# A change to a kernel

A Trainium2 kernel in raw Bass. Each change is traced through the code before it is run; then its result is given, and at the end why.

## The inputs

From the reference program:

~~~python
D_MODEL = 2048
BATCH = 1
SEQ = 512
DEPTH = 1
DEC_BATCH = 1
DEC_SEQ = 32
PAST_LEN = 128
CHUNK = 64
EPS = 1e-6
NEG = -1e30
GLA_HEADS = 4
GLA_DK = D_MODEL // 2 // GLA_HEADS
GLA_DV = D_MODEL // GLA_HEADS
GLA_GATE_RANK = 16
GLA_TAU = 16.0
SWA_HEADS = 16
SWA_KV_HEADS = 4
SWA_GROUP = SWA_HEADS // SWA_KV_HEADS
SWA_HEAD_DIM = 64
SWA_WINDOW = 128
SWA_BACK_CHUNKS = SWA_WINDOW // CHUNK
N_MEM = 256
MEM_HEADS = 4
MEM_HEAD_DIM = 256
REL_BUCKETS = 32
REL_MAX_DIST = 128
PEER_HEADS = 8
PEER_N_KEYS = 128
PEER_N_EXPERTS = PEER_N_KEYS * PEER_N_KEYS
PEER_QDIM = 256
PEER_TOPK = 16
PEER_BLOCK = 128
IN_SIZES = (GLA_HEADS * GLA_DK, GLA_HEADS * GLA_DK, GLA_HEADS * GLA_DV, GLA_HEADS * GLA_DV, GLA_GATE_RANK,
            SWA_HEADS * SWA_HEAD_DIM, SWA_KV_HEADS * SWA_HEAD_DIM, SWA_KV_HEADS * SWA_HEAD_DIM,
            MEM_HEADS * MEM_HEAD_DIM, 3 * D_MODEL)
IN_TOTAL = sum(IN_SIZES)
kernel_name = 'hybrid_stream_gla_swa_mem_peer'
~~~

The reference program's inputs, by name, type and shape:

~~~text
x_prompt: float32 [1, 512, 2048]
x_sample: float32 [1, 32, 2048]
mem_prompt: float32 [1, 256, 2048]
cache_mem_k: float32 [1, 1, 256, 4, 256]
cache_mem_v: float32 [1, 1, 256, 4, 256]
cache_swa_k: float32 [1, 1, 128, 4, 64]
cache_swa_v: float32 [1, 1, 128, 4, 64]
state_gla: float32 [1, 1, 4, 256, 512]
g_mix: float32 [1, 2048]
w_in: float32 [1, 2048, 14864]
w_gla_a2: float32 [1, 16, 1024]
b_gla_a: float32 [1, 1024]
g_gla_o: float32 [1, 512]
w_gla_o: float32 [1, 2048, 2048]
swa_sinks: float32 [1, 16]
w_swa_o: float32 [1, 1024, 2048]
g_mem: float32 [1, 2048]
w_mem_kv: float32 [1, 2048, 2048]
w_mem_o: float32 [1, 1024, 2048]
w_out: float32 [1, 2048, 2048]
rel_table: float32 [32, 16]
g_ffn: float32 [1, 2048]
w_peer_q: float32 [1, 2048, 2048]
g_peer_q: float32 [1, 256]
peer_keys: float32 [1, 8, 2, 128, 128]
peer_u: float32 [1, 16384, 2048]
peer_v: float32 [1, 16384, 2048]
g_final: float32 [2048]
~~~

## The kernel

This version passes the check below. Parts that the changes do not touch are left out, as marked.

~~~python
import math
from contextlib import ExitStack
import numpy as np
import concourse.bass as bass
from concourse import mybir
F32 = mybir.dt.float32
F32R = mybir.dt.float32r
U32 = mybir.dt.uint32
ALU = mybir.AluOpType
ACT = mybir.ActivationFunctionType
AX_X = mybir.AxisListType.X
P = 128
D_MODEL = 2048
KD = D_MODEL // P
SEQ, DEC_SEQ = 512, 32
T = SEQ + DEC_SEQ
HALF = T // 2
HALVES = ((0, HALF), (HALF, HALF))
N_MEM = 256
# ... lines 20 to 23 left out
GLA_HEADS, GLA_DK, GLA_DV, GLA_RANK, GLA_TAU = 4, 256, 512, 16, 16.0
SWA_HEADS, SWA_KV, SWA_GROUP, SWA_HD, SWA_WINDOW = 16, 4, 4, 64, 128
BAND = SWA_WINDOW + CHUNK
MEM_HEADS, MEM_HD = 4, 256
REL_BUCKETS, REL_MAX_DIST = 32, 128
PEER_HEADS, N_KEYS, PEER_HD, TOPK = 8, 128, 256, 16
PIECE_K = 8
PIECE = PIECE_K * P
RING = 4
# ... lines 33 to 37 left out
TD = 416
SPARSE = T - TD
SLOTS = PEER_HEADS * TOPK
VSET = 4
N_SETS = N_KEYS // VSET
SET_PIECES = VSET * KD // PIECE_K
# ... lines 44 to 47 left out
PIECES_UP = N_KEYS * 2
# ... lines 49 to 55 left out
AT_UP = AT_PQ + PIECES_SQUARE
AT_DOWN = AT_UP + PIECES_UP
# ... lines 58 to 80 left out
G_MIX, G_MEM, G_FFN, G_FINAL, G_GLA, G_PEER, G_ALL = 0, 16, 32, 48, 64, 68, 70
# ... lines 82 to 84 left out
        self.first = list(ahead)
# ... lines 86 to 119 left out
class Core:
    def __init__(self, nc, ctx, io):
        self.nc, self.io = nc, io
        self.ps = ctx.enter_context(nc.psum_tensor("ps", [P, 8, 512], F32))
# ... lines 124 to 127 left out
        self.gain = ctx.enter_context(nc.sbuf_tensor("gain_sb", [P, G_ALL], F32))
# ... lines 129 to 140 left out
        self.ones = self.const[:, C_ONES:C_ONES + P]
        self.eps = self.const[:, C_EPS:C_EPS + 1]
    def sem(self, name):
        return self.ctx.enter_context(self.nc.semaphore(name))
# ... lines 145 to 187 left out
    def use_piece(self, pe, slot, i, blocks, first_k=0, frees=True):
        pe.wait_ge(self.split_done, i + 1)
        held(pe)
        for kk, (accs, his, los, first, last, *more) in enumerate(blocks, first_k):
            before, done = more or (None, None)
            if before and needed(before[1]):
                pe.wait_ge(before[0], before[1])
                held(pe)
            at = self.halves_at(slot)
            hi = self.whi[:, at, kk * P:(kk + 1) * P]
            lo = self.wlo[:, at, kk * P:(kk + 1) * P]
            for acc, x in zip(accs, his):
                pe.matmul(acc, hi, x, start=first, stop=False)
            for acc, x in zip(accs, los):
                pe.matmul(acc, hi, x, start=False, stop=False)
            for acc, x in zip(accs, his):
                mm = pe.matmul(acc, lo, x, start=False, stop=last)
            if done:
                mm.then_inc(done, 1)
        if frees:
            mm.then_inc(self.piece_used, 1)
    def acc(self, buf, halves=HALVES):
        return [self.ps[:, 2 * buf + h, 0:n] for h, (_, n) in enumerate(halves)]
    def acc_view(self, buf, rows=P):
        return self.ps[0:rows, 2 * buf:2 * buf + 2, 0:HALF]
def halves_of(x):
    return x.rearrange("p (h t) -> p h t", h=2)
def parts(x, k, halves=HALVES):
    return [x[:, k, t0:t0 + n] for t0, n in halves]
class Norm:
    def __init__(self, core, ctx, name, x, n_chunks, n, gain_at, hi, lo, bank, x_ready, x_value=16):
        nc = core.nc
        sb = lambda s, shape: ctx.enter_context(nc.sbuf_tensor(f"{name}_{s}", shape, F32))
        self.core, self.x, self.n_chunks, self.n, self.gain_at = core, x, n_chunks, n, gain_at
        self.hi, self.lo = hi, lo
        self.sq, self.std, self.rstd = sb("sq", [P, 2, n]), sb("std", [P, n]), sb("rstd", [P, n])
# ... lines 224 to 226 left out
        self.sq_ready, self.sq_used = core.sem(f"{name}_sq_ready"), core.sem(f"{name}_sq_used")
        self.std_ready, self.rstd_ready = core.sem(f"{name}_std_ready"), core.sem(f"{name}_rstd_ready")
        self.scaled = core.sem(f"{name}_scaled")
# ... lines 230 to 232 left out
        self.sum = [core.ps[:, bank + j, 0:h] for j in range(2)]
        self.sum_view = core.ps[:, bank:bank + 2, 0:h]
        self.halves = ((0, h), (h, h))
# ... lines 236 to 240 left out
    def square(self, act, k):
        act.wait_ge(self.x_ready, self.x_value(k))
        if needed(k - 1):
            act.wait_ge(self.sq_used, k - 1)
        act.activation(self.sq[:, k % 2, :], self.x[:, k, :], ACT.Square).then_inc(self.sq_ready, 1)
    def root(self, act):
        act.wait_ge(self.sq_used, self.n_chunks)
        act.activation(self.std[:, :].rearrange("p (h t) -> p h t", h=2), self.sum_view, ACT.Sqrt,
                       bias=self.core.eps, scale=1.0 / (self.n_chunks * P)).then_inc(self.std_ready, 1)
# ... lines 250 to 256 left out
    def add_square(self, pe, k, slot, first, last):
        pe.wait_ge(self.sq_ready, k + 1)
        held(pe)
        for out, (t0, n) in zip(self.sum, self.halves):
            mm = pe.matmul(out, self.core.ones, self.sq[:, slot, t0:t0 + n], start=first, stop=last)
        mm.then_inc(self.sq_used, 1)
# ... lines 263 to 265 left out
    def invert(self, dve):
        dve.wait_ge(self.std_ready, 1)
        dve.reciprocal(self.rstd[:, :], self.std[:, :]).then_inc(self.rstd_ready, 1)
    def scale(self, dve, out=None):
        dve.wait_ge(self.rstd_ready, 1)
        g = lambda k: self.core.gain[:, self.gain_at + k:self.gain_at + k + 1]
        def rest(k):
            dve.wait_ge(self.hi_ready, k + 1)
            dve.tensor_tensor(self.lo[:, k, :], self.tmp[:, k % 2, :], self.hi[:, k, :].bitcast(F32),
                              ALU.subtract).then_inc(self.lo_ready, 1)
        for k in range(self.n_chunks):
            if self.four_ready and k % 4 == 0:
                dve.wait_ge(self.four_ready[k // 4], 16)
            if out is None:
                if needed(k - 1):
                    dve.wait_ge(self.lo_ready, k - 1)
            if out is not None:
                dve.scalar_tensor_tensor(out[:, k, :], self.x[:, k, :], g(k), self.rstd[:, :], ALU.mult,
                                         ALU.mult).then_inc(self.scaled, 1)
                continue
            dve.scalar_tensor_tensor(self.tmp[:, k % 2, :], self.x[:, k, :], g(k), self.rstd[:, :],
                                     ALU.mult, ALU.mult).then_inc(self.scaled, 1)
            if k:
                rest(k - 1)
        if out is None:
            rest(self.n_chunks - 1)
class Beside:
    def __init__(self, core, name, hi, lo, at, func, to, pieces=2):
        self.core, self.hi, self.lo, self.at, self.func, self.to = core, hi, lo, at, func, to
        self.pieces = pieces
        self.ready, self.stored = core.sem(f"{name}_ready"), core.sem(f"{name}_stored")
    def stage(self, ctx, name):
        self.out = ctx.enter_context(self.core.nc.sbuf_tensor(f"{name}_beside", [P, T], F32, side="right"))
    def piece(self, pe, n, phase, piece, lo_ready=None, acc=3, after=None):
        after = n if after is None else after
# ... lines 301 to 303 left out
        before = lambda k: (lo_ready[0], lo_ready[1] + k // lo_ready[2] + 1) if lo_ready else None
# ... lines 305 to 311 left out
        piece = k0 // PIECE_K
# ... lines 313 to 320 left out
        for piece in range(self.pieces):
# ... lines 322 to 332 left out
def stage_memory_kv(core, h_hi, h_lo, kv, kv_stored):
    nc, io = core.nc, core.io
    FOUR, SQUARES, X_SUM, X_SCALE, POOL_FIRST = 4, 3, 6, 7, RING
    with ExitStack() as ctx:
# ... lines 337 to 339 left out
        squares, std, rstd = sb("squares", [P, N_MEM]), sb("std", [P, N_MEM]), sb("rstd", [P, N_MEM])
# ... lines 341 to 343 left out
        tmp_ready, hi_ready, lo_ready, sq_ready = sem("tmp_ready"), sem("hi_ready"), sem("lo_ready"), sem("sq_ready")
        sq_added, sum_ready, std_ready, rstd_ready = sem("sq_added"), sem("sum_ready"), sem("std_ready"), sem("rstd_ready")
# ... lines 346 to 353 left out
        added = total = core.ps[:, 6, 0:N_MEM]
        sq = lambda k: x[:, k, :]
# ... lines 356 to 362 left out
        def _(sp):
            part = lambda n: slice(FOUR * n, FOUR * n + FOUR)
# ... lines 365 to 400 left out
        def _(act):
# ... lines 402 to 419 left out
            for b in range(MEM_BLOCKS):
                for piece in range(2):
# ... lines 422 to 428 left out
                    if piece == 0:
                        for k in x_squares_of(b):
                            square_x(k)
                        if b == X_SCALE:
                            act.wait_ge(sum_ready, 2)
                            act.activation(halves_of(x_std[:, :]), x_total, ACT.Sqrt, bias=core.eps,
                                           scale=1.0 / D_MODEL).then_inc(std_ready, 1)
# ... lines 436 to 440 left out
                if b == 0:
                    act.wait_ge(core.const_loaded, 16)
                    act.wait_ge(sum_ready, 1)
                    act.activation(std[:, :], total, ACT.Sqrt, bias=core.eps,
                                   scale=1.0 / D_MODEL).then_inc(std_ready, 1)
# ... lines 446 to 448 left out
        def _(dve):
# ... lines 450 to 460 left out
            def add(k, total, square, result, ready, done):
# ... lines 462 to 498 left out
class Winograd:
# ... lines 500 to 510 left out
        self.core, self.hi, self.lo, self.stage, self.at = core, hi, lo, stage, at
# ... lines 512 to 516 left out
        self.copied, self.added = sem("copied"), sem("added")
# ... lines 518 to 545 left out
        first, rest = slice(0, HALF), slice(HALF, T)
# ... lines 547 to 602 left out
        first, rest = slice(0, HALF), slice(HALF, T)
# ... lines 604 to 631 left out
    def result(self, dve, name, n, stored):
        first, rest = slice(0, HALF), slice(HALF, T)
        m0, m1 = 2 * (n % 2), 2 * (n % 2) + 1
        part = lambda m, t: self.stage[:, m, t]
        bank = lambda p: self.core.ps[:, p, 0:HALF]
        to, a, p, after = {
            "u2": (part(m0, rest), part(m0, first), 4, None), "u3": (part(m1, first), part(m0, rest), 0, "u2"),
            "u4": (part(m0, rest), part(m0, rest), 1, "u3"), "c22": (part(m1, rest), part(m1, first), 1, "u3"),
            "c21": (part(m1, first), part(m1, first), 2, "c22"), "c11": (part(m0, first), part(m0, first), 5, "u2"),
            "c12": (part(m0, rest), part(m0, rest), 6, "u4")}[name]
# ... lines 642 to 751 left out
        core.shift = 7 * PAIRS - 4 * PAIRS
def stage_gla(core, later, rows_out, second):
    nc, io = core.nc, core.io
    KC, VC = GLA_DK // P, GLA_DV // P
    NP = SEQ // P
    PAIRS = [(n * P, P) for n in range(NP)] + [(SEQ, DEC_SEQ)]
    ps, ident = core.ps, core.ident
    with ExitStack() as ctx:
        sb = lambda name, shape: ctx.enter_context(nc.sbuf_tensor(f"gla_sb_{name}", shape, F32))
        a_low, a2, bias = second.a_low, second.a2, second.bias
# ... lines 762 to 777 left out
        ssq, std, inv = sb("ssq", [P, NP + 1]), sb("std", [P, NP + 1]), sb("inv", [P, NP + 1])
        silu, o_tok = r, v_tok
        squares = z_min
# ... lines 781 to 787 left out
        GROUP, GROUPS = second.GROUP, len(second.loaded)
# ... lines 789 to 796 left out
        blocks = [f"{b}" for b in range(NP)]
# ... lines 798 to 824 left out
        def _(sp):
# ... lines 826 to 852 left out
            def pieces(h):
# ... lines 854 to 992 left out
        def _(act):
# ... lines 994 to 996 left out
            def head(h):
# ... lines 998 to 1002 left out
                for c in range(KC):
                    if c:
                        act.wait_ge(dve_s.sem, dve_s.at("min1", h))
                    act.activation(halves_of(z_abs[:, c, :]), core.acc_view(c), ACT.Abs,
                                   bias=bias[:, c:c + 1]).then_inc(*act_s.did(f"abs{c}"))
# ... lines 1008 to 1044 left out
                for b, (t0, w) in enumerate(PAIRS):
# ... lines 1046 to 1050 left out
                    act.wait_ge(act_s.sem, act_s.at(name_of("sq", b), h))
                    held(act)
                    act.activation(std[0:w, b:b + 1], ssq[0:w, b:b + 1], ACT.Sqrt, bias=core.eps[0:w],
                                   scale=1.0 / GLA_DV).then_inc(*act_s.did(name_of("std", b)))
                    act.wait_ge(dve_s.sem, dve_s.at(name_of("inv", b), h))
                    held(act)
                    act.activation(o_tok[0:w, b, :], o, ACT.Copy,
                                   scale=inv[0:w, b:b + 1]).then_inc(*act_s.did(name_of("o", b)))
# ... lines 1059 to 1080 left out
        def _(dve):
            def head(h):
# ... lines 1083 to 1183 left out
                for c in range(VC):
                    gain = core.gain[:, G_GLA + c:G_GLA + c + 1]
                    dve.scalar_tensor_tensor(out[:, c, SEQ:T], ps[:, 5, c * DEC_SEQ:(c + 1) * DEC_SEQ], gain,
                                             silu[:, c, SEQ:T], ALU.mult, ALU.mult)
                    last = dve.scalar_tensor_tensor(out[:, c, 0:SEQ], ps[:, c, 0:SEQ], gain,
                                                    silu[:, c, 0:SEQ], ALU.mult, ALU.mult)
                last.then_inc(*dve_s.did("out"))
            def invert(b, h):
                w = PAIRS[b][1]
                dve.wait_ge(act_s.sem, act_s.at(name_of("std", b), h))
                held(dve)
                dve.reciprocal(inv[0:w, b:b + 1], std[0:w, b:b + 1]).then_inc(*dve_s.did(name_of("inv", b)))
# ... lines 1196 to 1223 left out
def stage_swa(core, later, rows_out, memory_head):
    nc, io = core.nc, core.io
    ps, ident = core.ps, core.ident
    NB = len(BLOCKS)
    N_REL = BAND + CHUNK - 1
    with ExitStack() as ctx:
        sb = lambda name, shape: ctx.enter_context(nc.sbuf_tensor(f"swa_sb_{name}", shape, F32))
        table, buckets = sb("table", [REL_BUCKETS, SWA_HEADS]), sb("buckets", [REL_BUCKETS, N_REL])
        rows = sb("rows", [SWA_HEADS, N_REL])
        bias = sb("bias", [P, SWA_KV * 2, BAND])
# ... lines 1234 to 1331 left out
        def _(pe):
# ... lines 1333 to 1369 left out
            def weighted(u, g):
# ... lines 1371 to 1375 left out
                for pair in range(2):
                    for j, w in enumerate(widths):
                        if u == N_CHUNKS and j == 0:
                            values = cache_v[g % 2]
                        else:
                            tile = max(u - 2, 0) if j == 0 else u
                            values = v_tok[0:w, tile:tile + 2, :]
# ... lines 1383 to 1529 left out
def stage_memory(core, later, rows_out, side, first):
    nc, io = core.nc, core.io
    ps, ident = core.ps, core.ident
    TILES = [(t0, P) for t0 in range(0, SEQ, P)] + [(SEQ, DEC_SEQ)]
    NT, KC, MC = len(TILES), MEM_HD // P, N_MEM // P
    SIDE_AT = 2
    with ExitStack() as ctx:
# ... lines 1537 to 1562 left out
        scale = MEM_HD ** -0.5
# ... lines 1564 to 1593 left out
        def _(pe):
# ... lines 1595 to 1614 left out
            def weighted(u, h):
# ... lines 1616 to 1620 left out
                values = v_tok if u < NT - 1 else cache_v[h % 2]
# ... lines 1622 to 1654 left out
        def _(act):
            def exps(u, h):
# ... lines 1657 to 1661 left out
                act.activation(p[0:n, u % 2, :], ps[0:n, u % 2, 0:N_MEM], ACT.Exp,
                                         bias=neg_max[0:n, u % 2:u % 2 + 1], scale=scale,
# ... lines 1664 to 1736 left out
class Rows:
    def __init__(self, core, ctx):
        self.rows = ctx.enter_context(core.nc.sbuf_tensor("rows_out", [P, 4, T], F32))
# ... lines 1740 to 1744 left out
class Side:
    GROUP = 2
# ... lines 1747 to 1751 left out
        self.bias = right("bias", [P, GLA_DK // P])
# ... lines 1753 to 1757 left out
    def load(self, sp, source):
        rows = source.rearrange("b p t -> p b t")
# ... lines 1760 to 1770 left out
class SplitLoad:
    REST = ((BR_AHEAD, 12), (12, KD))
    def __init__(self, core, name, first, second, source):
        self.core, self.ahead, self.loaded = core, core.br_loaded, [core.sem(f"{name}_loaded{s}") for s in range(len(self.REST))]
        self.hi_ready, self.lo_ready = core.sem(f"{name}_hi_ready"), core.sem(f"{name}_lo_ready")
        self.first, self.second, self.source = first, second, source.rearrange("b p t -> p b t")
# ... lines 1777 to 1782 left out
    def halves(self, x):
# ... lines 1784 to 1804 left out
def stage_merge(core, merged_hi, merged_lo, terms):
    nc, io = core.nc, core.io
    with ExitStack() as ctx:
        ctx.enter_context(nc.sbuf_tensor("br_hi_place", [P, KD, T], F32R))
        lo = ctx.enter_context(nc.sbuf_tensor("br_lo", [P, KD, T], F32R))
        gate, other = terms[:, 0:3, :], terms[:, 3:5, :]
        part = ctx.enter_context(nc.sbuf_tensor("br_part", [P, 2, T], F32))
# ... lines 1812 to 1847 left out
                    act.wait_ge(dve_s.sem, dve_s.at("part" if b == 2 else f"y{b}", j))
# ... lines 1849 to 1864 left out
                act.wait_ge(dve_s.sem, dve_s.at("sum", j))
# ... lines 1866 to 1874 left out
                    dve.wait_ge(dve_s.sem, dve_s.at("sum", j - 2))
# ... lines 1876 to 1883 left out
                dve.tensor_tensor(terms, y1, halves_of(other[:, 1, :]), ALU.add).then_inc(*dve_s.did("part"))
# ... lines 1885 to 1888 left out
                dve.tensor_tensor(acc, acc, terms, ALU.add).then_inc(*dve_s.did("sum"))
# ... lines 1890 to 1892 left out
def stage_output_and_query(core, hi, lo):
    nc, io = core.nc, core.io
    with ExitStack() as ctx:
        x = ctx.enter_context(nc.sbuf_tensor("oq_x", [P, KD, T], F32))
        stage = ctx.enter_context(nc.sbuf_tensor("oq_stage", [P, 4, T], F32))
        x_loaded, added = core.sem("oq_x_loaded"), core.sem("oq_added")
# ... lines 1899 to 1901 left out
        norm = Norm(core, ctx, "ffn", x, KD, T, G_FFN, hi, lo, 6, added, lambda k: k + 1)
        block = ctx.enter_context(nc.Block())
        rows = lambda name: io[name].rearrange("b p t -> p b t")
        squares, squares_sum = core.acc_view(2), norm.tmp[:, 0, :]
# ... lines 1906 to 1992 left out
        def _(dve):
            def add_square(k):
                dve.wait_ge(norm.sq_ready, k + 1)
                square = halves_of(norm.sq[:, k % 2, :])
                if k == 0:
                    dve.tensor_copy(squares, square).then_inc(norm.sq_used, 1)
                    return
                dve.wait_ge(norm.sq_used, k)
                dve.tensor_tensor(halves_of(squares_sum) if k == KD - 2 else squares, squares, square,
                                  ALU.add).then_inc(norm.sq_used, 1)
# ... lines 2003 to 2012 left out
NT = len(TILES)
SPARSE_TILE, SHORT = 3, TD - 3 * P
class Up:
    def __init__(self, core, ctx, hi, lo):
        self.core, self.hi, self.lo = core, hi, lo
        self.out = ctx.enter_context(core.nc.sbuf_tensor("up_out", [P, 2, TD], F32))
        self.ready = core.sem("up_ready")
# ... lines 2020 to 2029 left out
        for piece in range(2):
            self.piece(pe, n, phase, piece)
    def scalar(self, act, pair, parity):
# ... lines 2033 to 2041 left out
        act.dma_start(row(self.core.io["up"], n), self.out[:, parity, :]).then_inc(self.stored[parity], 16)
class Sparse:
# ... lines 2044 to 2046 left out
        self.core = core
        self.expert, self.weight = sb("expert", [P, SLOTS], U32), sb("weight", [P, SLOTS])
        self.dot = self.coef = sb("dot", [P, SLOTS])
        first = sb("first", [P, 2 * VSET * TD])
# ... lines 2051 to 2060 left out
    def gather(self, pool, table, buf, s, used):
        if needed(s - GATHERS + 1):
            pool.wait_ge(used, s - GATHERS + 1)
# ... lines 2064 to 2075 left out
    def add_down(self, dve, buf, s):
# ... lines 2077 to 2083 left out
        dve.scalar_tensor_tensor(self.token_rows, buf[:, s % GATHERS, :], c, self.token_rows, ALU.mult,
                                 ALU.add).then_inc(self.summed, 1)
def stage_select(core, up, sparse):
    nc, io = core.nc, core.io
    ps = core.ps
    KC = PEER_HD // P
    K2 = TOPK * TOPK
    with ExitStack() as ctx:
        sb = lambda name, shape, dt=F32: ctx.enter_context(nc.sbuf_tensor(f"sel_sb_{name}", shape, dt))
        q, qn, sq = sb("q", [P, KC, T]), sb("qn", [P, KC, T]), sb("sq", [P, KC, T])
        std, rstd = sb("std", [P, T]), sb("rstd", [P, T])
# ... lines 2095 to 2109 left out
        pe_s = Steps(sem("pe"), ["sum", "scores"])
        act_s = Steps(sem("act"), ["sc", "sc_s", "sq", "std", "e"], ["sq", "std"])
        dve_s = Steps(sem("dve"), ["max1", "idx1", "rep", "max2", "idx2", "rstd", "qn0", "qn1", "cand", "bmax1",
# ... lines 2113 to 2125 left out
        def _(pe):
            def sums(h):
                pe.wait_ge(act_s.sem, act_s.at("sq", h))
# ... lines 2129 to 2133 left out
                mm.then_inc(*pe_s.did("sum"))
# ... lines 2135 to 2170 left out
        def _(act):
# ... lines 2172 to 2175 left out
            def square(h):
                act.wait_ge(q_loaded, 16 * (h + 1))
                held(act)
                act.activation(sq[:, :, :], q[:, :, :], ACT.Square).then_inc(*act_s.did("sq"))
            def root(h):
                act.wait_ge(pe_s.sem, pe_s.at("sum", h))
                held(act)
                act.activation(halves_of(std[:, :]), core.acc_view(0), ACT.Sqrt, bias=core.eps,
                               scale=1.0 / PEER_HD).then_inc(*act_s.did("std"))
            def head(h, last=False):
# ... lines 2186 to 2189 left out
                act.activation(sc[:, 0:8, :],
                               ps[:, 2:4, :].rearrange("p b (u k) -> p (b u) k", k=N_KEYS),
                               ACT.Copy).then_inc(*act_s.did("sc"))
                act.activation(sc[0:SHORT, 8:10, :],
                               ps[0:SHORT, 4, 0:2 * N_KEYS].rearrange("p (u k) -> p u k", k=N_KEYS),
                               ACT.Copy).then_inc(*act_s.did("sc_s"))
# ... lines 2196 to 2223 left out
        def _(dve):
# ... lines 2225 to 2227 left out
            def normalize(h):
                dve.wait_ge(act_s.sem, act_s.at("std", h))
# ... lines 2230 to 2232 left out
                dve.reciprocal(rstd[:, :], std[:, :]).then_inc(*dve_s.did("rstd"))
                dve.wait_ge(dve_s.sem, dve_s.at("rstd", h))
                dve.wait_ge(q_loaded, 16 * (h + 1))
                held(dve)
                for c in range(KC):
                    dve.scalar_tensor_tensor(qn[:, c, :], q[:, c, :], core.gain[:, G_PEER + c:G_PEER + c + 1],
                                             rstd[:, :], ALU.mult, ALU.mult).then_inc(*dve_s.did(f"qn{c}"))
            def head(h, last=False):
# ... lines 2241 to 2270 left out
                dve.tensor_tensor(cand[:, :, :].rearrange("p n (i j) -> p n i j", j=TOPK),
                                            top[:, :, 0, :].unsqueeze(3).to_broadcast(shape),
                                            top[:, :, 1, :].unsqueeze(2).to_broadcast(shape), ALU.add).then_inc(*dve_s.did("cand"))
# ... lines 2274 to 2312 left out
                for part in range(2):
                    dve.tensor_tensor(grid(part), rank[:, part].unsqueeze(3).to_broadcast(shape),
                                                iota16.unsqueeze(1).unsqueeze(1).to_broadcast(shape), ALU.is_equal).then_inc(*dve_s.did(f"hot{part}"))
                dve.wait_ge(dve_s.sem, at_step("hot1"))
                held(dve)
                for part in range(2):
                    dve.tensor_tensor(grid(part), grid(part),
                                                top_f[:, :, part, :].unsqueeze(2).to_broadcast(shape), ALU.mult).then_inc(*dve_s.did(f"val{part}"))
# ... lines 2321 to 2324 left out
                for part in range(2):
                    dve.tensor_reduce(at(part), grid(part), AX_X, ALU.add).then_inc(*dve_s.did(f"id{part}"))
                dve.wait_ge(act_s.sem, act_s.at("e", h) - (2 if last else 0))
                held(dve)
                dve.tensor_reduce(total[:, :], e[:, :, :], AX_X, ALU.add).then_inc(*dve_s.did("total"))
                dve.wait_ge(dve_s.sem, at_step("total"))
                held(dve)
                dve.reciprocal(inv[:, :], total[:, :]).then_inc(*dve_s.did("inv"))
# ... lines 2333 to 2340 left out
            dve.scalar_tensor_tensor(sparse.expert[:, :], chosen[:, SPARSE_TILE, 0, :], float(N_KEYS),
                                     chosen[:, SPARSE_TILE, 1, :], ALU.mult, ALU.add)
            dve.tensor_copy(sparse.weight[:, :], chosen[:, SPARSE_TILE, 2, :])
def stage_gates(core, up, sparse, hi, lo):
    nc, io = core.nc, core.io
    ps = core.ps
    GROUP, BANKS = 4, 2
# ... lines 2348 to 2350 left out
    with ExitStack() as ctx:
        sb = lambda name, shape, dt=F32: ctx.enter_context(nc.sbuf_tensor(f"g_sb_{name}", shape, dt))
        rows, cols = sb("rows", [P, BANKS, GROUP, N_KEYS]), sb("cols", [P, BANKS, GROUP, N_KEYS])
        g = sb("g", [P, 2, N_KEYS, G_TILE])
        ident_r = sb("ident", [P, P], F32R)
        buf = sb("u_rows", [P, GATHERS, D_MODEL])
# ... lines 2357 to 2362 left out
        def _(sp):
            core.load_pieces(sp, AT_UP_GATES + RING, AT_DOWN + RING)
        @block.gpsimd
        def _(pool):
            s = 0
            for n, i in enumerate(range(AT_UP_GATES + AHEAD, AT_DOWN + AHEAD)):
# ... lines 2369 to 2376 left out
        def _(pe):
            pe.wait_ge(ident_ready, 1)
            for k in range(KD):
                to = ps[:, k // 4, (k % 4) * P:(k % 4 + 1) * P]
                pe.matmul(to, hi[:, k, TD:T], ident_r[:, :], start=True, stop=False)
                mm = pe.matmul(to, lo[:, k, TD:T], ident_r[:, :], start=False, stop=True)
            mm.then_inc(sparse.x_ready, 1)
            def tile(q):
# ... lines 2385 to 2387 left out
                for n in range(STEPS):
# ... lines 2389 to 2396 left out
                    for t in range(GROUP):
                        mm = pe.matmul(ps[:, 4 + n % 2, t * N_KEYS:(t + 1) * N_KEYS], rows[:, n % 2, t, :],
# ... lines 2399 to 2404 left out
        def _(dve):
            s = 0
            for group in range(TD // GROUP):
                if needed(group - 1):
                    dve.wait_ge(product, group - 1)
                for t in range(GROUP):
                    token = GROUP * group + t
                    of = lambda c: sparse.turned[:, c, token:token + 1]
                    dve.tensor_scalar(rows[:, group % 2, t, :], iota, of(0), of(2), ALU.is_equal, ALU.mult)
# ... lines 2414 to 2423 left out
        def _(act):
            act.activation(ident_r[:, :], core.ident, ACT.Copy).then_inc(ident_ready, 1)
            act.dma_start(sparse.first_up[:, :, :], io["up"].rearrange("b p t -> p b t")[:, 0:VSET, :]
                          ).then_inc(sparse.first_up_loaded, 16)
            for q in range(G_TILES):
                parity = q % 2
                if needed(q // 2):
                    act.wait_ge(stored[parity], 16 * (q // 2))
                for n in range(STEPS):
# ... lines 2433 to 2435 left out
                    act.activation(g[:, parity, :, at:at + GROUP].rearrange("p c t -> p t c"),
                                   ps[:, 4 + n % 2, :].rearrange("p (t c) -> p t c", t=GROUP), ACT.Copy
                                   ).then_inc(copied, 1)
                    if n == STEPS - 1:
                        act.wait_ge(copied, STEPS * (q + 1))
                        act.dma_start(io["gate"][q], g[:, parity, :, :]).then_inc(stored[parity], 16)
                        act.activation(sparse.first_gate[:, q, :].rearrange("p (c t) -> p c t", t=G_TILE),
                                       g[:, parity, 0:VSET, :], ACT.Copy).then_inc(sparse.first_gate_copied, 1)
                    for p in UP_AFTER[n]:
                        if p % 2:
                            b = UP_SELECT + UP_TILE * q + p // 2
                            up.scalar(act, b // 2, b % 2)
def stage_experts(core, sparse, up_blocks):
    nc, io = core.nc, core.io
    ps = core.ps
    LAST = N_SETS - 1
# ... lines 2452 to 2457 stand in the diff
    FIRST_REST_AT = {j: (c,) for c, j in enumerate((10, 11, 12, 13))}
    with ExitStack() as ctx:
        sb = lambda name, shape, dt=F32: ctx.enter_context(nc.sbuf_tensor(f"ex_{name}", shape, dt))
        up = [sparse.first_up, sb("up", [P, VSET, TD])]
        gate = [sparse.first_gate, sb("gate", [P, G_TILES, VSET * G_TILE])]
        c_all = sb("c", [P, VSET, TD])
        c_hi, c_lo = sb("c_hi", [P, 2 * VSET, TD], F32R), sb("c_lo", [P, 2 * VSET, TD], F32R)
        y = sb("y", [P, KD, T])
        buf = sb("v_rows", [P, GATHERS, D_MODEL])
        squares = sb("squares", [P, T])
# ... lines 2468 to 2474 stand in the diff
        block_ready, added = sem("block_ready"), sem("added")
        copied_by_act, tokens_added = sem("copied_by_act"), sem("tokens_added")
        norm = Norm(core, ctx, "last", y, KD, T, G_FINAL, None, None, 0, added,
                    lambda k: KD * LAST + k + 1)
        block = ctx.enter_context(nc.Block())
        rows = lambda name: io[name].rearrange("b p t -> p b t")
        down_at = lambda G: SET_PIECES * G + AT_DOWN
        add_block = lambda s: 3 * (s % DOWN_SLOTS) + 1
        add_piece = lambda s: SET_PIECES * (FIRST_ADDS + s // DOWN_SLOTS) + add_block(s) // 2
        @block.sync
        def _(sp):
            for parity in range(2):
                sp.wait_ge(sparse.gates_stored[parity], 16 * ((G_TILES + 1 - parity) // 2))
                sp.wait_ge(up_blocks.stored[parity], 16 * (N_KEYS // 2))
            for n in range(4):
                sp.dma_start(y[:, 4 * n:4 * n + 4, :], rows("x2")[:, 4 * n:4 * n + 4, :]).then_inc(y_loaded[n], 16)
# ... lines 2491 to 2499 stand in the diff
                pool.wait_ge(sparse.gates_stored[parity], 16 * ((G_TILES + 1 - parity) // 2))
            s = 0
            for i in range(AT_DOWN + AHEAD, N_PIECES):
                while s < SLOTS and add_piece(s - GATHERS) + 2 <= i - AT_DOWN - RING:
                    sparse.gather(pool, "v", buf, s, sparse.summed)
                    s += 1
                if i == AT_DOWN + AHEAD:
# ... lines 2507 to 2532 stand in the diff
                    core.use_piece(pe, (AT_DOWN + piece) % RING, down_at(G) + piece, blocks)
            def both(q):
                values(2 * q, 0)
                values(2 * q + 1, 1)
            rounds(pe, SPARSE_SETS // 2, both)
            values(SPARSE_SETS, 0)
            pe.wait_ge(copied_by_act, 1)
            for k in range(KD):
# ... lines 2541 to 2555 stand in the diff
                parity = G % 2
                if needed(G - 1):
                    act.wait_ge(weighed, VSET * (G - 1))
                act.dma_start(up[parity][:, :, :], rows("up")[:, VSET * G:VSET * (G + 1), :]
                              ).then_inc(terms_loaded[parity], 16)
                act.dma_start(gate[parity][:, :, :].rearrange("p q (c t) -> p q c t", c=VSET),
                              io["gate"].rearrange("q p c t -> p q c t")[:, :, VSET * G:VSET * (G + 1), :]
                              ).then_inc(terms_loaded[parity], 16)
            for G in range(N_SETS):
                for c in range(VSET):
                    s = VSET * (G % 2) + c
                    act.wait_ge(weighed, VSET * G + c + 1)
                    if needed(G - 1):
                        act.wait_ge(core.piece_used, down_at(G - 1))
                    act.activation(c_hi[:, s, :], c_all[:, c, :], ACT.Copy).then_inc(hi_done, 1)
                if G == 0:
                    for parity in range(2):
                        act.wait_ge(sparse.gates_stored[parity], 16 * ((G_TILES + 1 - parity) // 2))
                        act.wait_ge(up_blocks.stored[parity], 16 * (N_KEYS // 2))
                    load_terms(1)
                    act.wait_ge(sparse.dotted, SLOTS)
                    act.activation(sparse.coef[:, :], sparse.dot[:, :], ACT.Gelu).then_inc(sparse.gelu_done, 1)
                    act.wait_ge(added, KD // 2)
                if G + 2 < N_SETS:
                    load_terms(G + 2)
                if G == SPARSE_SETS + 1:
# ... lines 2582 to 2602 stand in the diff
            def weigh(G, c):
                parity = G % 2
                if G == 0 and c == 0:
                    dve.wait_ge(sparse.first_up_loaded, 16)
                    dve.wait_ge(sparse.first_gate_copied, G_TILES)
                elif c == 0:
                    dve.wait_ge(terms_loaded[parity], 32 * ((G + 1) // 2))
                if needed(G):
                    dve.wait_ge(lo_done, VSET * (G - 1) + c + 1)
                dve.tensor_tensor(by_tile(c_all[:, c, :]), by_tile(up[parity][:, c, :]),
                                  gate[parity][:, :, c * G_TILE:(c + 1) * G_TILE], ALU.mult).then_inc(weighed, 1)
            def rest(G, c):
# ... lines 2615 to 2629 stand in the diff
                rest(0, c - 1)
            rest(0, VSET - 1)
            s = 0
            for G in range(N_SETS):
                for j in range(KD):
                    if j % 2 == 0:
                        dve.wait_ge(block_ready, SET_PIECES * G + j // 2 + 1)
                    else:
                        dve.wait_ge(core.piece_used, down_at(G) + j // 2 + 1)
                    if needed(G):
# ... lines 2640 to 2646 stand in the diff
                            weigh(G + 1, c)
# ... lines 2648 to 2654 stand in the diff
                                          ALU.mult).then_inc(sparse.coef_done, 1)
                    if j % 3 == 1 and s < SLOTS and G >= FIRST_ADDS:
                        sparse.add_down(dve, buf, s)
                        s += 1
                if G == SPARSE_SETS + 1:
                    dve.wait_ge(summed_or_turned, 1)
                    for n in range(4):
                        at = y[:, 4 * n:4 * n + 4, TD:T]
# ... lines 2663 to 2675 stand in the diff
        with ExitStack() as ctx:
            hi = ctx.enter_context(core.nc.sbuf_tensor("h_hi", [P, KD, T], F32R))
            lo = ctx.enter_context(core.nc.sbuf_tensor("h_lo", [P, KD, T], F32R))
            with ExitStack() as norm_ctx:
                kv = norm_ctx.enter_context(core.nc.sbuf_tensor("mem_kv_stage", [P, 2, N_MEM], F32))
                kv_stored = [core.sem(f"mem_kv_stored{u}") for u in range(2)]
                stage_memory_kv(core, hi, lo, kv, kv_stored)
                stage_input_projection(core, hi, lo, kv_stored, rows_out)
            later = Beside(core, "later", hi, lo, AT_LATER, ACT.Copy, core.io["proj"][IN_BLOCKS - LATER:])
            later.stage(right, "later")
            with ExitStack() as memory_ctx:
                memory_head = MemoryHead(core, memory_ctx)
                stage_swa(core, later, rows_out, memory_head)
                second = Side(core, right)
                stage_memory(core, later, rows_out, second, memory_head)
        stage_gla(core, later, rows_out, second)
def stage_peer(core):
    with ExitStack() as kept:
        sparse = Sparse(core, kept)
        with ExitStack() as ctx:
# ... lines 2696 to 2700 left out
            sparse.turned = ctx.enter_context(core.nc.sbuf_tensor("sp_turned", [P, 3, TD], F32))
# ... lines 2702 to 2705 left out
def build(nc, shapes):
# ... lines 2707 to 2710 left out
    scratch = {
# ... lines 2712 to 2716 left out
        "up": [N_KEYS, P, TD]}
# ... lines 2718 to 2721 left out
        core = Core(nc, ctx, io)
# ... lines 2723 to 2730 left out
def weight_pieces(w_mem_kv, w_in, w_gla_o, w_swa_o, w_mem_o, w_out, w_peer_q, peer_u, peer_v):
    out = np.empty((N_PIECES, P, PIECE_K, P), np.float32)
    sizes = [GLA_HEADS * GLA_DK] * 2 + [GLA_HEADS * GLA_DV] * 2 + [
        GLA_RANK, SWA_HEADS * SWA_HD, SWA_KV * SWA_HD, SWA_KV * SWA_HD, MEM_HEADS * MEM_HD, 3 * D_MODEL]
    gq, gk, gv, gr, ga, sq, sk, sv, mq, gates = np.split(w_in, np.cumsum(sizes)[:-1], axis=1)
    ga = np.concatenate([ga, np.zeros((D_MODEL, P - GLA_RANK), np.float32)], axis=1)
    w_all = np.concatenate([ga, gq, gk, gv, gr, sq, mq, sk, sv, gates], axis=1)
# ... lines 2738 to 2748 left out
    out[AT_UP:AT_DOWN] = u.reshape(-1, P, PIECE_K, P)
    v = peer_v.reshape(P, N_SETS, VSET, SET_PIECES, 2, P).transpose(1, 3, 0, 4, 2, 5)
    out[AT_DOWN:] = v.reshape(-1, P, PIECE_K, P)
    return out.reshape(N_PIECES, P, PIECE)
def shape_constants():
# ... lines 2754 to 2757 left out
    c[:, C_TRI:C_TRI + P] = np.triu(np.ones((P, P)))
# ... lines 2759 to 2819 left out
~~~

## The check

Each version is built for the chip and then run in the instruction-level simulator with its race detector on. The run must end, and the outputs must be finite and agree with the reference within bounds. A version can fail by a data race, a semaphore race, a deadlock, NaN or inf, wrong values, a read of memory that it has not written, or a refusal by the build. The simulator fills memory that was never written with NaN and refuses most reads of bytes that still belong to an earlier tile.

## Change 1, to the kernel above

~~~diff
--- before.py
+++ after.py
@@ -2452,6 +2452,8 @@
     SPARSE_SETS = -(-SLOTS // DOWN_SLOTS)
     FIRST_ADDS = 1
     POOL_SCALED, STORES = 6, ((6, 9), (9, 12), (12, 14), (14, KD))
+    CUT, TWICE = TD // 2, KD // 2
+    BEHIND = 5
     WEIGH_AT = {j: (c,) for c, j in enumerate((0, 2, 4, 6))}
     REST_AT = {j: (c,) for c, j in enumerate((8, 9, 11, 12))}
     FIRST_WEIGH_AT = {j: (c,) for c, j in enumerate((8, 9, 10, 11))}
@@ -2468,7 +2470,9 @@
         sem = lambda name: core.sem(f"ex_{name}")
         summed_or_turned = sem("summed_or_turned")
         out_stored, pool_scaled = sem("stored"), sem("pool_scaled")
-        rstd = core.acc_view(1)
+        later_part, first_part = slice(CUT, T), slice(0, CUT)
+        part_sum = [ps[:, 0, 0:T - CUT], ps[:, 1, 0:CUT]]
+        part_rstd = [ps[:, 2, 0:T - CUT], ps[:, 3, 0:CUT]]
         y_loaded = [sem(f"y_loaded{n}") for n in range(4)]
         terms_loaded = [sem(f"terms_loaded{s}") for s in range(2)]
         weighed, hi_done, lo_done = sem("weighed"), sem("hi_done"), sem("lo_done")
@@ -2491,9 +2495,16 @@
                 if n < AHEAD:
                     core.load_piece(sp, (AT_DOWN + n) % RING, AT_DOWN + RING + n)
             core.load_pieces(sp, AT_DOWN + RING + AHEAD, N_PIECES)
+            for first, end in ((POOL_SCALED, POOL_SCALED + BEHIND), (POOL_SCALED + BEHIND, KD)):
+                sp.wait_ge(norm.scaled, end - POOL_SCALED)
+                sp.dma_start(rows("y")[:, first:end, later_part], y[:, first:end, later_part]).then_inc(out_stored, 16)
+            sp.wait_ge(pool_scaled, POOL_SCALED)
+            sp.dma_start(rows("y")[:, 0:POOL_SCALED, later_part], y[:, 0:POOL_SCALED, later_part]
+                         ).then_inc(out_stored, 16)
             for first, end in ((0, 3), (3, POOL_SCALED)):
-                sp.wait_ge(pool_scaled, end)
-                sp.dma_start(rows("y")[:, first:end, :], y[:, first:end, :]).then_inc(out_stored, 16)
+                sp.wait_ge(pool_scaled, POOL_SCALED + end)
+                sp.dma_start(rows("y")[:, first:end, first_part], y[:, first:end, first_part]
+                             ).then_inc(out_stored, 16)
         @block.gpsimd
         def _(pool):
             for parity in range(2):
@@ -2507,26 +2518,28 @@
                     pool.wait_ge(lo_done, VSET)
                 core.split_piece(pool, i % RING, i, i // RING)
             pool.wait_ge(copied_by_act, 1 + POOL_SCALED)
-            pool.wait_ge(norm.rstd_ready, 1)
-            for k in range(POOL_SCALED):
-                pool.tensor_tensor(y[:, k, :], y[:, k, :], norm.rstd[:, :], ALU.mult).then_inc(pool_scaled, 1)
+            for n, part in enumerate((later_part, first_part)):
+                pool.wait_ge(norm.rstd_ready, n + 1)
+                for k in range(POOL_SCALED):
+                    pool.tensor_tensor(y[:, k, part], y[:, k, part], norm.rstd[:, part], ALU.mult
+                                       ).then_inc(pool_scaled, 1)
         @block.tensor
         def _(pe):
-            def values(G, parity):
+            def values(G, parity, pieces=range(SET_PIECES), t0=0, t1=TD):
                 first = isinstance(G, int) and G <= 1
                 if isinstance(G, int) and G == 1:
                     pe.wait_ge(added, KD * G - 3)
                 if not first:
                     pe.wait_ge(lo_done, VSET * G + VSET)
                     held(pe)
-                for piece in range(SET_PIECES):
+                for piece in pieces:
                     blocks = []
                     for half in range(2):
                         j = 2 * piece + half
                         free = (added, KD * G + j - 3)
                         for c in range(VSET):
                             s = VSET * parity + c
-                            blocks.append(([ps[:, 4 + j % 4, 0:TD]], [c_hi[:, s, :]], [c_lo[:, s, :]], c == 0,
+                            blocks.append(([ps[:, 4 + j % 4, t0:t1]], [c_hi[:, s, t0:t1]], [c_lo[:, s, t0:t1]], c == 0,
                                            c == VSET - 1, (lo_done, VSET * G + c + 1) if first and j == 0 else
                                            free if c == 0 else None,
                                            block_ready if c == VSET - 1 and half == 0 else None))
@@ -2541,15 +2554,29 @@
                 mm = pe.transpose(ps[:, k // 4, (k % 4) * P:(k % 4 + 1) * P],
                                   buf[:, 0, k * P:(k + 1) * P], core.ident)
             mm.then_inc(summed_or_turned, 1)
-            for G in range(SPARSE_SETS + 1, N_SETS):
+            for G in range(SPARSE_SETS + 1, LAST):
                 values(G, G % 2)
-            pe.wait_ge(norm.sq_used, KD - 1)
-            for out, (t0, n) in zip(norm.sum, norm.halves):
-                pe.matmul(out, core.ones, squares[:, t0:t0 + n], start=True, stop=False)
-            pe.wait_ge(norm.sq_ready, KD)
-            for out, (t0, n) in zip(norm.sum, norm.halves):
-                mm = pe.matmul(out, core.ones, norm.sq[:, (KD - 1) % 2, t0:t0 + n], start=False, stop=True)
-            mm.then_inc(summed_or_turned, 1)
+            values(LAST, LAST % 2, range(TWICE // 2))
+            values(LAST, LAST % 2, range(TWICE // 2, SET_PIECES), CUT, TD)
+            def first_tokens(j):
+                pe.wait_ge(added, KD * LAST + KD + (j - TWICE) - 3)
+                piece = j // 2
+                core.use_piece(pe, (AT_DOWN + piece) % RING, down_at(LAST) + piece, [
+                    ([ps[:, 4 + j % 4, 0:CUT]], [c_hi[:, VSET * (LAST % 2) + c, 0:CUT]],
+                     [c_lo[:, VSET * (LAST % 2) + c, 0:CUT]], c == 0, c == VSET - 1, None,
+                     block_ready if c == VSET - 1 else None)
+                    for c in range(VSET)], first_k=VSET * (j % 2), frees=False)
+            def add_up(n, part, used, ready):
+                pe.wait_ge(norm.sq_used, used)
+                pe.matmul(part_sum[n], core.ones, squares[:, part], start=True, stop=False)
+                pe.wait_ge(norm.sq_ready, ready)
+                pe.matmul(part_sum[n], core.ones, norm.sq[:, 1, part], start=False, stop=True
+                          ).then_inc(summed_or_turned, 1)
+            first_tokens(TWICE)
+            add_up(0, later_part, KD - 1, KD)
+            for j in range(TWICE + 1, KD):
+                first_tokens(j)
+            add_up(1, first_part, KD + TWICE - 2, KD + TWICE)
         @block.scalar
         def _(act):
             def load_terms(G):
@@ -2582,21 +2609,43 @@
                     act.wait_ge(sparse.summed, SLOTS)
                     act.activation(buf[:, 0, :], sparse.token_rows, ACT.Copy).then_inc(copied_by_act, 1)
             act.activation(norm.std[:, 0:1], core.eps, ACT.Sqrt)
-            for k in range(KD):
+            for k in range(TWICE):
                 norm.square(act, k)
                 if k < POOL_SCALED:
                     act.wait_ge(norm.sq_ready, k + 1)
                     act.activation(y[:, k, :], y[:, k, :], ACT.Copy, scale=core.gain[:, G_FINAL + k:G_FINAL + k + 1]
                                    ).then_inc(copied_by_act, 1)
-            act.wait_ge(summed_or_turned, 2)
-            act.activation(halves_of(norm.std[:, :]), norm.sum_view, ACT.Sqrt, bias=core.eps,
-                           scale=1.0 / D_MODEL).then_inc(norm.std_ready, 1)
-            act.wait_ge(norm.rstd_ready, 1)
-            act.activation(rstd, halves_of(norm.rstd[:, :]), ACT.Copy).then_inc(copied_by_act, 1)
+            def square(k, part):
+                act.activation(norm.sq[:, k % 2, part], y[:, k, part], ACT.Square).then_inc(norm.sq_ready, 1)
+            def root(n, part):
+                act.wait_ge(summed_or_turned, n + 2)
+                act.activation(norm.std[:, part], part_sum[n], ACT.Sqrt, bias=core.eps,
+                               scale=1.0 / D_MODEL).then_inc(norm.std_ready, 1)
+            def copy_rstd(n, part):
+                act.wait_ge(norm.rstd_ready, n + 1)
+                act.activation(part_rstd[n], norm.rstd[:, part], ACT.Copy).then_inc(copied_by_act, 1)
+            for k in range(TWICE, KD):
+                act.wait_ge(added, KD * LAST + k + 1)
+                act.wait_ge(norm.sq_used, k - 1)
+                square(k, later_part)
+            for k in range(TWICE, KD):
+                act.wait_ge(added, KD * LAST + TWICE + k + 1)
+                if k == TWICE + 1:
+                    act.wait_ge(summed_or_turned, 2)
+                else:
+                    act.wait_ge(norm.sq_used, KD - 1 if k == TWICE else TWICE + k - 2)
+                square(k, first_part)
+                if k == TWICE:
+                    root(0, later_part)
+                if k == TWICE + 2:
+                    copy_rstd(0, later_part)
+            root(1, first_part)
+            copy_rstd(1, first_part)
             for first, end in STORES:
-                act.wait_ge(norm.scaled, end - POOL_SCALED)
-                act.dma_start(rows("y")[:, first:end, :], y[:, first:end, :]).then_inc(out_stored, 16)
-            act.wait_ge(out_stored, 16 * (2 + len(STORES)))
+                act.wait_ge(norm.scaled, KD - POOL_SCALED + end - POOL_SCALED)
+                act.dma_start(rows("y")[:, first:end, first_part], y[:, first:end, first_part]
+                              ).then_inc(out_stored, 16)
+            act.wait_ge(out_stored, 16 * (5 + len(STORES)))
         @block.vector
         def _(dve):
             by_tile = lambda ap: ap.rearrange("p (q t) -> p q t", t=G_TILE)
@@ -2615,15 +2664,22 @@
                 dve.wait_ge(hi_done, VSET * G + c + 1)
                 dve.tensor_tensor(c_lo[:, VSET * (G % 2) + c, :], c_all[:, c, :],
                                   c_hi[:, VSET * (G % 2) + c, :].bitcast(F32), ALU.subtract).then_inc(lo_done, 1)
-            def add_square(k):
+            def add_square(k, part=slice(0, T)):
                 dve.wait_ge(norm.sq_ready, k + 1)
                 if k == 1:
                     dve.tensor_tensor(squares[:, :], norm.sq[:, 0, :], norm.sq[:, 1, :],
                                       ALU.add).then_inc(norm.sq_used, 2)
                     return
-                dve.wait_ge(norm.sq_used, k)
-                dve.tensor_tensor(squares[:, :], squares[:, :], norm.sq[:, k % 2, :],
+                dve.wait_ge(norm.sq_used, k if k < KD else k - 1)
+                dve.tensor_tensor(squares[:, part], squares[:, part], norm.sq[:, k % 2, part],
                                   ALU.add).then_inc(norm.sq_used, 1)
+            def invert(n, part):
+                dve.wait_ge(norm.std_ready, n + 1)
+                dve.reciprocal(norm.rstd[:, part], norm.std[:, part]).then_inc(norm.rstd_ready, 1)
+            def scale(n, k, part):
+                dve.wait_ge(copied_by_act, 1 + POOL_SCALED + n + 1)
+                dve.scalar_tensor_tensor(y[:, k, part], y[:, k, part], core.gain[:, G_FINAL + k:G_FINAL + k + 1],
+                                         part_rstd[n], ALU.mult, ALU.mult).then_inc(norm.scaled, 1)
             weigh(0, 0)
             for c in range(1, VSET):
                 weigh(0, c)
@@ -2640,7 +2696,8 @@
                         dve.wait_ge(added, KD * (G - 1) + j + 1)
                     elif j % 4 == 0:
                         dve.wait_ge(y_loaded[j // 4], 16)
-                    dve.tensor_tensor(y[:, j, 0:TD], ps[:, 4 + j % 4, 0:TD], y[:, j, 0:TD],
+                    dense = slice(CUT if G == LAST and j >= TWICE else 0, TD)
+                    dve.tensor_tensor(y[:, j, dense], ps[:, 4 + j % 4, dense], y[:, j, dense],
                                       ALU.add).then_inc(added, 1)
                     if G < LAST:
                         for c in (WEIGH_AT if G else FIRST_WEIGH_AT).get(j, ()):
@@ -2648,7 +2705,7 @@
                         for c in (REST_AT if G else FIRST_REST_AT).get(j, ()):
                             rest(G + 1, c)
                     elif j >= 2:
-                        add_square(j - 1)
+                        add_square(j - 1, later_part if j > TWICE else slice(0, T))
                     if G == 0 and j == KD - 1:
                         dve.wait_ge(sparse.gelu_done, 1)
                         dve.tensor_tensor(sparse.coef[:, :], sparse.coef[:, :], sparse.weight[:, :],
@@ -2663,13 +2720,21 @@
                         dve.tensor_tensor(at, ps[:, n, :].rearrange("p (k t) -> p k t", t=SPARSE), at,
                                           ALU.add).then_inc(tokens_added, 1)
             dve.wait_ge(tokens_added, 4)
-            dve.wait_ge(norm.std_ready, 1)
-            dve.reciprocal(norm.rstd[:, :], norm.std[:, :]).then_inc(norm.rstd_ready, 1)
-            dve.wait_ge(copied_by_act, 1 + POOL_SCALED + 1)
+            for j in range(TWICE, KD):
+                dve.wait_ge(block_ready, SET_PIECES * N_SETS + (j - TWICE) + 1)
+                dve.tensor_tensor(y[:, j, first_part], ps[:, 4 + j % 4, first_part], y[:, j, first_part],
+                                  ALU.add).then_inc(added, 1)
+                if j > TWICE:
+                    add_square(TWICE + j - 1, first_part)
+                if j == TWICE + 1:
+                    invert(0, later_part)
+                if j >= TWICE + 3:
+                    scale(0, POOL_SCALED + j - TWICE - 3, later_part)
+            for k in range(POOL_SCALED + BEHIND, KD):
+                scale(0, k, later_part)
+            invert(1, first_part)
             for k in range(POOL_SCALED, KD):
-                dve.scalar_tensor_tensor(halves_of(y[:, k, :]), halves_of(y[:, k, :]),
-                                         core.gain[:, G_FINAL + k:G_FINAL + k + 1], rstd, ALU.mult,
-                                         ALU.mult).then_inc(norm.scaled, 1)
+                scale(1, k, first_part)
 def stage_attention(core):
     with ExitStack() as kept, ExitStack() as right:
         rows_out = Rows(core, kept)
~~~

### Trace

1. Hunks in order.
- Constants: `CUT` = 416//2 = 208, `TWICE` = 8, `BEHIND` = 5.
- `rstd` removed; `later_part` = 208:544 (336 wide), `first_part` = 0:208; `part_sum` in banks 0 and 1, `part_rstd` in banks 2 and 3.
- SP: stores of `y` by part, waits on `norm.scaled`, `pool_scaled`.
- Pool: scales rows 0..5 twice, waits on `rstd_ready` 1 and 2.
- PE `values`: piece range and columns `t0:t1`.
- PE tail: set LAST split; `first_tokens` reuses ring slots with `frees=False`; `add_up`.
- ACT: squares, roots, `copy_rstd` by part; final wait 16·9.
- DVE: `add_square` by part, `invert`, `scale`, `dense`, new tail loop.

2. Numbers. `N_SETS` = 32, LAST = 31, `SET_PIECES` = 4·16/8 = 8, `RING` = 4. Write A = KD·LAST = 496. `added` reaches A+j+1 after block j of the last set, A+16 at its end, then A+17..A+24 for tail j = 8..15. Widths 336 and 208 fit one bank of 512. `DOWN_SLOTS` is left out; SPARSE_SETS+1 below LAST is needed for the printed loops.

3. Weight reuse. Are pieces 4..7 of the last set still in place for `first_tokens`? They use slots (AT_DOWN+4..7) % 4, four different slots, and they are the last pieces before `N_PIECES`, so no load or split follows them. `halves_at(slot)` is left out. `AHEAD` and the separate `split_done`/`piece_used` counters leave open whether the split buffers hold four pieces or fewer; the printed lines do not decide this. `first_k=VSET * (j % 2)` gives kk 0..3 or 4..7, matching half·4+c in `values`.

4. Banks 4..7 in the tail. `first_tokens(j)` waits `added` ≥ A+16+(j−8)−3. For j=8 that is A+13, the add of block 12, last reader of bank 4. j=11: A+16, block 15, bank 7. j=12: A+17, tail add j=8, bank 4. j=15: A+20, tail add j=11, bank 7. Each bank is released by its own reader. `block_ready` is 256 after `values`; `done` adds one per `first_tokens`, and DVE waits 256+(j−8)+1. With `frees=False` no matmul carries two increments.

5. `sq_used` and `sq_ready`. `add_square(1)` gives 2; `add_square(k)` gives k+1 up to k=14, value 15. In the tail, j=9..15 call k=16..22, giving 16..22. k=16 waits `sq_used` ≥ 15, k=22 waits 21: each is the previous add. `sq_ready`: 8 full squares, 16 after the later squares, 17..24 for first-part k=8..15. `add_square(16)` waits 17 and reads slot 0, written by square(8, first). `add_square(22)` waits 23, slot 0, square 14. The later part is chosen for j>8, that is k=8..14; k=1..7 run at full width, as ACT wrote them.

6. Slot reuse of `norm.sq` on ACT. Later squares: k=8 waits `sq_used` ≥ 7, `add_square(6)` on slot 0; k=15 waits 14, `add_square(13)` on slot 1. First squares: k=8 waits 15, beyond `add_square(6)`. k=9 writes slot 1, columns 0:208, last read by `add_square(7)`, already covered by the 15 waited one trip earlier. k=10 waits 16, which is `add_square(16)`, the reader of square 8. k=15 waits 21, `add_square(21)`, reader of square 13 on slot 1. The `added` wait A+8+k+1 is A+17 for k=8, the tail add of row 8.

7. `add_up`. n=0 waits `sq_used` 15, reads `squares[:, later]`, waits `sq_ready` 16, reads slot 1 later columns (row 15). Tail adds write only `squares[:, first]`, columns disjoint from these. n=1 waits 22 and 24: rows 0..14 in `squares`, row 15 in slot 1. Both sums hold 16 rows. Each group opens with `start=True` in its own bank.

8. Banks 0..3 against earlier use. The transposes wrote them and DVE read them under `tokens_added`. PE waits for `added` counts that DVE issues after those reads, and `sq_used` 15 later still; the explicit `dve.wait_ge(tokens_added, 4)` precedes the tail. ACT's `copy_rstd(0)` into bank 2 waits `rstd_ready` 1, which `invert(0)` raises after that wait. Bank 0: PE write, ACT read after `summed_or_turned` 2. Bank 1: after 3. Bank 2: ACT write, DVE read after `copied_by_act` ≥ 1+6+1 = 8; bank 3 after 9. No two engines share a bank unordered. `scale` has one PSUM tensor input and `copy_rstd` writes fp32, which the Trainium skill's page "PSUM — Partial Sum Buffer" allows. Pool operands are all SBUF.

9. Does anything wait in a cycle?
- PE: ft(8), `add_up(0)`, ft(9..15), `add_up(1)`. `add_up(0)` needs `sq_used` 15 (main loop, j=15) and `sq_ready` 16 (`added` A+16, `sq_used` 14); neither needs later PE work.
- ACT: sq8 (A+17), root0 (summed 2), sq9 (A+18), sq10 (A+19, used 16), copy0 (rstd 1), sq11 (A+20, used 17).
- DVE j=9: add, `add_square(16)` needs sq8, `invert(0)` needs root0. j=10: `add_square(17)` needs sq9. j=11: add gives A+20, `add_square(18)` needs sq10, `scale(0,6)` needs copy0, which follows sq10 and needs only `invert(0)`. j=15: `add_square(22)` needs sq14 (A+23, used 20), available.
- sq15 needs A+24 and used 21; then `add_up(1)`, root1, `invert(1)`, copy1, `scale(1,·)`. Every wait is met by earlier work.

10. In-place scaling of `y`. `scale(0,k)` covers k=6..10 at j=11..15, then 11..15: counts 1..10. Could it overwrite later columns before ACT squared them? It waits `copied_by_act` 8 ← `rstd_ready` 1 ← `std_ready` 1 ← summed 2 ← `sq_ready` 16, so all later squares had completed. `scale(1,k)` sits behind `sq_ready` 24 by the same chain, which also covers the tail adds through A+24. Pool waits `copied_by_act` ≥ 7 for the gain copies of rows 0..5, then reads only the `rstd` part just signalled; `invert(1)` writes the other columns. The `std[:, 0:1]` warm-up write precedes root1 by many completed ACT instructions chained through `sq_ready` 24. Rows 0..7 are complete at full width in the main loop; rows 8..15 get 208:416 there and 0:208 in the tail.

11. Stores. SP: `scaled` ≥ 5 for rows 6..10, ≥ 10 for 11..15, `pool_scaled` ≥ 6 for rows 0..5 later, 9 and 12 for first part. ACT: 10+end−6 = 13, 16, 18, 20 for ends 9, 12, 14, 16. All rows and columns are stored once. Five SP and four ACT stores give 144, the value waited; only the total is waited, which needs every DMA. Each threshold on `pool_scaled`, `scaled`, `copied_by_act` has a single incrementing engine; `summed_or_turned` only PE.

12. Weighing. Counts, banks and slots all close, and no cycle appears. The riskiest new access is `first_tokens` rereading `whi`/`wlo` after `piece_used` was raised; on the printed lines it is closed by `core.load_pieces(sp, AT_DOWN + RING + AHEAD, N_PIECES)` and the split loop ending at `N_PIECES`, with four distinct slots. If `halves_at` folded slots together, wrong values would follow, but the printed lines do not show that. The forecast is a pass.

Verdict before the run: it passes the check (chance of passing: 77 in 100).

### Result

The version passed the check. It also gave the right result on a Trainium2 chip.

## Why change 1 passed

A near version failed with a data race:

~~~text
PsumBankConflict: PSUM bank conflict (core 0): PE WRITE(ps) and the earlier DVE READ(ps) both use PSUM bank 4, partitions 0-31, and nothing orders them: the earlier instruction is DVE instruction #4226 and engine PE is only synchronized with DVE instructions through #4224.
Prior Instruction I-34881 : DVE TensorTensor wait:S[ex_added]>=493 out=[dt.float32@ex_y_set+6736:[[8704, 128], [1, 208]]] in=[dt.float32@ps_set+2256:[[4096, 128], [1, 208]], dt.float32@ex_y_set+6736:[[8704, 128], [1, 208]]] op=AluOpType.add  update:S[ex_added]++1
[cut]
~~~

From that version to this one:

~~~diff
--- before.py
+++ after.py
@@ -2560,6 +2560,5 @@
             values(LAST, LAST % 2, range(TWICE // 2, SET_PIECES), CUT, TD)
             def first_tokens(j):
-                if j >= TWICE + 4:
-                    pe.wait_ge(added, KD * LAST + KD + (j - 4 - TWICE) + 1)
+                pe.wait_ge(added, KD * LAST + KD + (j - TWICE) - 3)
                 piece = j // 2
                 core.use_piece(pe, (AT_DOWN + piece) % RING, down_at(LAST) + piece, [
~~~

The fragile place is `first_tokens(j)`, where PE opens a new group in bank `4 + j % 4` while DVE may still be finishing the main-loop adds of the last set. With `KD * LAST` = 496, bank 4 was last read by the add of block 12, which waits `added` ≥ 493 and raises it to 509. That is the prior instruction in the message: `wait:S[ex_added]>=493`, PSUM bank 4, 208 columns.

The near version waited only `if j >= TWICE + 4`, so j = 8 had no wait. The last `added` wait in `values` is `KD * G + j - 3` = 508 at j = 15, one add short of 509. PE's write to bank 4, which comes from `first_tokens(TWICE)` since no other PE write to that bank lies between the wait for 508 and `add_up(0)`, was therefore unordered against that read. The two touch columns 0:208 and 208:416, but the Trainium skill's page "PSUM — Partial Sum Buffer" states that two engines on one bank and quadrant collide even at disjoint columns.

The passing line `pe.wait_ge(added, KD * LAST + KD + (j - TWICE) - 3)` gives 509 to 512 for j = 8..11, the adds of blocks 12..15. For j ≥ 12 it equals the near version's value, 501 + j. In the near version j = 9..11 were already behind `add_up(0)`'s wait for `sq_ready` 16, which follows `added` 512.

The trace in hindsight. Step 4 decided it: "A+13, the add of block 12, last reader of bank 4" is 509, the wait the near version lacked.

Step 12 ranked the reread of `whi`/`wlo` in `first_tokens` as riskiest; the near version failed on that function's bank wait instead.

Step 10 is right that the warm-up write precedes root1 by "many completed ACT instructions". `act.activation(norm.std[:, 0:1], core.eps, ACT.Sqrt)` increments no semaphore, so no printed wait marks its own completion; the order rests on the squares that follow it in ACT's queue, whose completion root1 waits for through `sq_ready` 24 and `summed_or_turned` 3. The kernel before the change has the same pair of writes, separated by the squares, and the detector reported nothing.

Step 3 rested on the left-out `halves_at`, step 2 on `DOWN_SLOTS`. The right values in the simulator and on the chip settle both doubts.

To carry over. When a second matmul pass re-enters rotating PSUM banks right after a first pass, compute for its first trip into each bank the semaphore value that the bank's last reader raises and compare it with the highest value PE has waited for; disjoint columns in the same bank and quadrant give no safety.
